# A change to a kernel

A Trainium2 kernel in Tile for eight cores. Each change is traced through the code before it is run; then its result is given, and at the end why.

## The inputs

From the reference program:

~~~python
D_MODEL = 1024
BATCH = 1
SEQ = 256
DEPTH = 2
CHUNK = 64
Q_BLOCK = 128
SPARSE_Q_BLOCK = 64
D_MIX = D_MODEL
D_A = D_MIX // 2
D_B = D_MIX - D_A
HEAD_DIM = 64
A_HEADS = D_A // HEAD_DIM
B_HEADS = D_B // (2 * HEAD_DIM)
B_VDIM = 2 * HEAD_DIM
IDX_HEADS = 4
IDX_DIM = 64
TOPK_MAX = 256
ROPE_THETA = 500000.0
ROT_DIM = HEAD_DIM // 4
EPS = 1e-6
D_PLE = 256
NEG_INF = -1e30
D_IN = 3 * D_A + IDX_HEADS * IDX_DIM + IDX_DIM + IDX_HEADS + D_A + 4 * D_B
kernel_name = "hybrid_dsa_diffattn_sandwich_ple"
_drawn_inputs = setup_float32
def setup_float32(seed: int = 0) -> dict:
    key = jax.random.key(0)
    ks = jax.random.split(key, 14)
    f32 = jnp.float32
    def nrm(k, shape, scale):
        return jax.random.normal(k, shape, f32) * scale
    return {
        "x": nrm(ks[0], (BATCH, SEQ, D_MODEL), 1.0),
        "p": nrm(ks[1], (DEPTH, BATCH, SEQ, D_PLE), 1.0),
        "pre_norm_g": 1.0 + nrm(ks[2], (DEPTH, D_MODEL), 0.02),
        "w_in": nrm(ks[3], (DEPTH, D_MODEL, D_IN), D_MODEL ** -0.5),
        "w_out": nrm(ks[4], (DEPTH, D_MIX, D_MODEL), D_MIX ** -0.5),
        "post_norm_g": 1.0 + nrm(ks[5], (DEPTH, D_MODEL), 0.02),
        "lambda_q1": nrm(ks[6], (DEPTH, HEAD_DIM), 0.1),
        "lambda_k1": nrm(ks[7], (DEPTH, HEAD_DIM), 0.1),
        "lambda_q2": nrm(ks[8], (DEPTH, HEAD_DIM), 0.1),
        "lambda_k2": nrm(ks[9], (DEPTH, HEAD_DIM), 0.1),
        "subln_g": 1.0 + nrm(ks[10], (DEPTH, B_VDIM), 0.02),
        "w_ple_gate": nrm(ks[11], (DEPTH, D_MODEL, D_MODEL), D_MODEL ** -0.5),
        "w_ple_proj": nrm(ks[12], (DEPTH, D_PLE, D_MODEL), D_PLE ** -0.5),
        "ple_norm_g": 1.0 + nrm(ks[13], (DEPTH, D_MODEL), 0.02),
    }
def setup_float32(seed=0):
    import zlib
    import numpy as np
    out = dict(_drawn_inputs(seed))
    spreads = {}
    factors = {}
    for name, (base, spread) in spreads.items():
        noise = np.random.default_rng([zlib.crc32(name.encode()), seed]).standard_normal(out[name].shape)
        drawn = base * np.exp(spread * noise) if base else spread * noise
        out[name] = __import__('jax').numpy.asarray(drawn.astype(out[name].dtype))
    for name, factor in factors.items():
        out[name] = (out[name] * factor).astype(out[name].dtype)
    return out
def setup_inputs():
    return {k: jnp.asarray(v).astype(jnp.bfloat16) for k, v in setup_float32(0).items()}
~~~

## The kernel

This version passes the check below.

~~~python
import contextlib
import math
import numpy as np
import ml_dtypes
from concourse import mybir
import concourse.bass as bass
G8 = [list(range(8))]
F16, BF, F32, F32R = mybir.dt.float16, mybir.dt.bfloat16, mybir.dt.float32, mybir.dt.float32r
AF = mybir.ActivationFunctionType
OP = mybir.AluOpType
AX = mybir.AxisListType
NB = ml_dtypes.bfloat16
EPS = 1e-6
KP = [2 * (i % 4) + i // 4 for i in range(8)]
HEADS = (0, 2, 1, 3)
def input_shard_spec():
    eight = ("core_a", "core_b", "hbm")
    return {"x": (None, eight, None), "p": (None, None, eight, None)}
FILL = {
    "start": (8, 0), "gain": (6, 0), "hO": (2, 2), "zi": (4, 4), "sc": (6, 4), "rl": (0, 2), "hT": (1, 1),
    "gS": (3, 1), "tB": (4, 4), "tB1": (1, 4), "oB": (6, 3), "tA": (0, 4), "tA1": (1, 2), "oA1": (1, 1), "oA": (4, 0), "om": (0, 0), "y": (0, 0),
    "e": (12, 6), "u": (8, 0),
}
def _tables():
    h = lambda a: np.ascontiguousarray(a.astype(np.float16)).view(np.uint16)
    b = lambda a: np.ascontiguousarray(a.astype(NB)).view(np.uint16)
    pos = np.arange(256, dtype=np.float64)
    inv = 500000.0 ** (-np.arange(0, 16, 2, dtype=np.float64) / 16)
    ang = inv[:, None] * pos[None, :]
    cos = np.ones((64, 256)); sin = np.zeros((64, 256))
    cos[0:8] = cos[8:16] = np.cos(ang)
    sin[0:8] = sin[8:16] = np.sin(ang)
    cos2 = np.concatenate([cos, cos], 0); sin2 = np.concatenate([sin, sin], 0)
    rot = np.zeros((128, 128))
    for o in (0, 64):
        for j in range(8):
            rot[o + j + 8, o + j] = -1.0
            rot[o + j, o + j + 8] = 1.0
    p = np.arange(128)
    blk = (p[:, None] % 32 == p[None, :] % 32) / 1024.0
    sel4 = (p[:, None] % 32 == np.arange(32)[None, :]) * 1.0
    selg = (p[:, None] == p[None, :] // 32) * 1.0
    first = np.concatenate([h(np.eye(128)), h(blk), h(rot), h(sel4)], 1)
    later = np.concatenate([h(cos2), h(sin2)], 1)[0:16]
    per, adms = [], []
    for r in range(8):
        own = 32 * r + np.arange(32)
        j = np.arange(256)
        adm = np.where(j < 64 * (r // 2 + 1), -j * 2.0 ** -66, -1e30)[None] * np.ones((32, 1))
        adms.append(b(adm))
        sb = (p[:, None] < 64) * (p[None, :] == 64 * (r % 2) + p[:, None]) * 1.0
        sa = (p[:, None] >= 64) * (p[None, :] == 64 * (r % 2) + p[:, None] - 64) * 1.0
        per.append(np.concatenate([h(np.tile(cos2[:, own], 3)), h(np.tile(sin2[:, own], 3)), h(sb), h(sa)], 1))
    return first, h(selg)[0:4], later, np.stack(per), np.stack(adms)
def kernel(tc, ins, outs):
    nc = tc.nc
    pid = nc.partition_id()
    V, S, P, T, D = nc.vector, nc.scalar, nc.gpsimd, nc.tensor, nc.sync
    t_first, t_selg, t_later, t_per, t_adm = _tables()
    c_first = nc.inline_tensor(t_first, name="c_first")
    c_selg = nc.inline_tensor(t_selg, name="c_selg")
    c_later = nc.inline_tensor(t_later, name="c_later")
    c_per = nc.inline_tensor(t_per, name="c_per")
    c_adm = nc.inline_tensor(t_adm, name="c_adm")
    U16 = mybir.dt.uint16
    with contextlib.ExitStack() as st:
        cp = st.enter_context(tc.sbuf_pool(name="const", bufs=1))
        wp = st.enter_context(tc.sbuf_pool(name="weights", bufs=2))
        sp = st.enter_context(tc.sbuf_pool(name="work", bufs=1))
        pp = st.enter_context(tc.psum_pool(name="ps", bufs=6))
        wpp = st.enter_context(tc.psum_pool(name="warm", bufs=1))
        spp = st.enter_context(tc.psum_pool(name="sps", bufs=1))
        st.enter_context(tc.manual_schedule())
        def ps(shape, dt, name):
            return pp.tile(shape, dt, name=name, tag="ps")
        loads, win = [], [4]
        def load(out, in_):
            i = D.dma_start(out=out, in_=in_)
            loads.append(i)
            if len(loads) > win[0]:
                tc.add_manual_dep(i.ins, loads[-1 - win[0]].ins.name, mybir.DependencyInfo(
                    mybir.DependencyClass.Sync, mybir.DependencyReason.DATA), reason="window")
        x0 = cp.tile([128, 256], BF, name="x0")
        D.dma_start(out=x0[:], in_=ins["x"][0].rearrange("r (g c) -> g r c", g=4))
        CF = cp.tile([128, 416], U16, name="CF")
        S.preload_act_table_set("natural_log_exp_and_others")
        D.dma_start(out=CF[:], in_=c_first[:])
        PER = cp.tile([128, 448], U16, name="PER")
        S.dma_start(out=PER[:], in_=c_per[bass.ds(pid, 1)].rearrange("o p f -> (o p) f"))
        ADMt = cp.tile([32, 256], U16, name="ADMt")
        S.dma_start(out=ADMt[:], in_=c_adm[bass.ds(pid, 1)].rearrange("o p f -> (o p) f"))
        CL = cp.tile([128, 512], U16, name="CL")
        GR = cp.tile([4, 6, 256], BF, name="GR")
        SG4 = cp.tile([4, 128], U16, name="SG4")
        P.dma_start(out=SG4[:], in_=c_selg[:])
        for i, n in enumerate(("pre_norm_g", "post_norm_g", "ple_norm_g")):
            P.dma_start(out=GR[:, 2 * i:2 * i + 2, :], in_=ins[n][:, :].rearrange("l (g c) -> g l c", g=4))
        prow = cp.tile([32, 2, 256], BF, name="prow")
        P.dma_start(out=prow[:], in_=ins["p"][:, 0].rearrange("l r c -> r l c"))
        sgr = cp.tile([2, 128], BF, name="sgr")
        P.dma_start(out=sgr[:], in_=ins["subln_g"][:, :])
        lamr = cp.tile([1, 4, 128], BF, name="lamr")
        for i, n in enumerate(("lambda_q1", "lambda_k1", "lambda_q2", "lambda_k2")):
            P.dma_start(out=lamr[:, i, :], in_=ins[n][:, :].rearrange("l d -> (l d)").unsqueeze(0))
        W = [{}, {}]
        marks = {}
        def hold(mark, inst):
            if mark in marks:
                tc.add_manual_dep(marks[mark].ins, inst.ins.name, mybir.DependencyInfo(
                    mybir.DependencyClass.Sync, mybir.DependencyReason.DATA), reason="hold")
        def load_idx(l):
            w_in = ins["w_in"][l].rearrange("(a p) n -> p a n", p=128)
            d = W[l]
            d["idx"] = wp.tile([128, 8, 324], BF, name="w_idx")
            for a, b in ((0, 3), (3, 6), (6, 8)):
                load(d["idx"][:, a:b], w_in[:, a:b, 1536:1860])
        def load_ab(l):
            w_in = ins["w_in"][l].rearrange("(a p) n -> p a n", p=128)
            d = W[l]
            d["ab"] = wp.tile([128, 8, 2, 128], BF, name="w_ab")
            for j in (1, 0):
                load(d["ab"][:, :, j, 0:64], w_in[:, :, bass.ds(pid * 64 + 512 * j, 64)])
                load(d["ab"][:, :, j, 64:128], w_in[:, :, bass.ds(pid * 64 + (2372 + 512 * j), 64)])
        def load_vg(l):
            w_in = ins["w_in"][l].rearrange("(a p) n -> p a n", p=128)
            d = W[l]
            d["v"] = wp.tile([128, 8, 192], BF, name="w_v")
            hv = (pid // 2) * 128
            d["gt"] = wp.tile([128, 8, 2, 64], BF, name="w_gt")
            load(d["gt"][:, :, 0, :], w_in[:, :, bass.ds(pid * 64 + 3908, 64)])
            load(d["gt"][:, :, 1, :], w_in[:, :, bass.ds(pid * 64 + 1860, 64)])
            n = 2 if l else 4
            for a in range(0, 8, n):
                load(d["v"][:, a:a + n, 0:128], w_in[:, a:a + n, bass.ds(hv + 3396, 128)])
                marks[l, "v", a] = loads[-1]
            load(d["v"][:, :, 128:192], w_in[:, :, bass.ds(pid * 64 + 1024, 64)])
            marks[l, "v", 8] = loads[-1]
        def halves(l, name, j, t, src):
            for i in range(2):
                load(t[:, j, 512 * i:512 * i + 512], src[128 * j:128 * j + 128, 512 * i:512 * i + 512])
                marks[l, name, j, i] = loads[-1]
        def load_rest(l):
            win[0] = 6
            d = W[l]
            d["o"] = wp.tile([128, 8, 1024], BF, name="w_o")
            for j in (4, 5, 6, 7, 0, 1, 2, 3):
                halves(l, "o", j, d["o"], ins["w_out"][l])
            d["g"] = wp.tile([128, 8, 1024], BF, name="w_g")
            for j in KP:
                halves(l, "g", j, d["g"], ins["w_ple_gate"][l])
            d["pr"] = wp.tile([128, 2, 1024], BF, name="w_pr")
            for j in range(2):
                load(d["pr"][:, j], ins["w_ple_proj"][l][128 * j:128 * j + 128])
                marks[l, "pr", j] = loads[-1]
            win[0] = 4
        load_idx(0)
        load_ab(0)
        load_vg(0)
        load_rest(0)
        load_idx(1)
        load_ab(1)
        win[0] = 6
        load_vg(1)
        load_rest(1)
        f = lambda t, a, b: t[:, a:b].bitcast(F16)
        idh, BLK, ROT = f(CF, 0, 128), f(CF, 128, 256), f(CF, 256, 384)
        SEL4, SELG = f(CF, 384, 416), SG4[:].bitcast(F16)
        COS, SIN = f(CL, 0, 256), f(CL, 256, 512)
        SELH = idh[0:64, 0:64]
        PC, PSN = f(PER, 0, 96), f(PER, 96, 192)
        ADM = ADMt[:].bitcast(BF)
        SB, SA = f(PER, 192, 320), f(PER, 320, 448)
        wsrc = cp.tile([128, 512], BF, name="wsrc")
        V.memset(wsrc[:], 0.5)
        wps_ = wpp.tile([128, 512], F32, name="wps_")
        def warm(site, l=0):
            for _ in range(FILL[site][l]):
                T.matmul(wps_[:, 0:256], wsrc[:, 0:128], wsrc[:, 0:256], start=True, stop=True)
        warm("start")
        eps = cp.tile([128, 1], F32, name="eps")
        V.memset(eps[:], EPS)
        c40 = cp.tile([128, 1], F32, name="c40")
        V.memset(c40[:], 40.0)
        cone = cp.tile([128, 1], F32, name="cone")
        V.memset(cone[:], 1.0)
        one1 = cp.tile([1, 128], F32, name="one1")
        V.memset(one1[:], 1.0)
        BLK32 = cp.tile([128, 128], F32R, name="BLK32")
        V.tensor_copy(BLK32[:], BLK)
        V.memset(CL[:, 0:256].bitcast(F16), 1.0)
        V.memset(CL[:, 256:512].bitcast(F16), 0.0)
        ONE32 = cp.tile([128, 128], F32R, name="ONE32")
        V.tensor_scalar(ONE32[:], BLK, 0.0, 1.0 / 1024, OP.mult, OP.add)
        CMt = cp.tile([128, 128], BF, name="CMt")
        P.memset(CMt[:], 0.0)
        P.memset(CMt[0:64, 64:128], -1e30)
        ONt = cp.tile([128, 128], BF, name="ONt")
        P.memset(ONt[:], 1.0)
        CM, ONES = CMt[:], ONt[:]
        junk = sp.tile([128, 256], BF, name="junk")
        junkV = sp.tile([128, 256], F32, name="junkV")
        def sqsum(src, name, dt=F32R, eng=S):
            s = sp.tile([128, 1], dt, name=name + "_s")
            with nc.allow_low_precision(reason="sums are in float32, stored with 11 mantissa bits"):
                if eng is S:
                    S.activation(junk[:, 0:src.shape[1]], src, AF.Square, accum_out=s[:])
                else:
                    V.tensor_tensor_reduce(out=junkV[:, 0:src.shape[1]], in0=src, in1=src, scale=1.0, scalar=0.0, op0=OP.mult, op1=OP.add, accum_out=s[:])
            return s
        def rstd(parts, name):
            m = ps([128, 1], F32, name + "_m")
            for i, s in enumerate(parts):
                T.matmul(m[:], BLK32[:], s[:], start=(i == 0), stop=(i == len(parts) - 1))
            r = sp.tile([128, 1], F32, name=name + "_r")
            S.activation(r[:], m[:], AF.Ln, bias=eps[:])
            S.activation(r[:], r[:], AF.Exp, scale=-0.5)
            return r
        def to_T(src16, name, eng=V):
            t = ps([128, 2, 128], F16, name + "_p")
            d = sp.tile([128, 8, 32], F16, name=name)
            for b in range(2):
                T.transpose(t[:, b, :], src16[:, 128 * b:128 * b + 128], idh)
            (S.copy if eng is S else V.tensor_copy)(d[:].rearrange("p a r -> p (a r)"), t[:].rearrange("p a r -> p (a r)"))
            return d
        def rowmm(out, lhs, w, start, stop, c0=0):
            n = out.shape[1]
            for j in range(4):
                T.matmul(out[32 * j:32 * j + 32, :], lhs, w[:, 256 * j + c0:256 * j + c0 + n], start=start, stop=stop, skip_group_check=True)
        def send(cc, i, dst, src, kind, pat):
            inc = cc.remote_dma_broadcast_einops(dst, src, remote_sem=cc.sems[i], **{kind: pat})
            cc.wait_inc(cc.sems[i], inc, acquire=[dst])
        GP = cp.tile([128, 6, 256], BF, name="GP")
        def gains(i):
            t = ps([128, 2, 256], F32, "gps")
            T.matmul(t[:].rearrange("p a b -> p (a b)"), SELG, GR[:, 2 * i:2 * i + 2, :].rearrange("p a b -> p (a b)"), start=True, stop=True)
            return t
        pT = cp.tile([128, 4, 32], F16, name="pT")
        nlam = cp.tile([128, 2], F32, name="nlam")
        sg = cp.tile([128, 2], F32, name="sg")
        def setup():
            lp = cp.tile([1, 2, 128], F32, name="lp")
            lr = lamr[:].rearrange("o (a b) d -> o a b d", b=2)
            V.tensor_tensor(lp[:], lr[:, :, 0, :], lr[:, :, 1, :], OP.mult)
            ls = cp.tile([1, 4], F32, name="ls")
            V.tensor_reduce(ls[:], lp[:].rearrange("o a (l d) -> o (a l) d", d=64), AX.X, OP.add)
            S.activation(ls[:], ls[:], AF.Exp)
            return ls
        def setup_pe(ls):
            t = ps([128, 32 * 4 + 6], F32, "pps")
            for k in range(4):
                T.matmul(t[:, 32 * k:32 * k + 32], prow[:, k // 2, 128 * (k % 2):128 * (k % 2) + 128], idh[0:32, 0:32], start=(k == 0), stop=True, skip_group_check=True)
            T.matmul(t[:, 128:130], sgr[:], idh[0:2, 0:2], start=False, stop=True, skip_group_check=True)
            T.matmul(t[:, 130:134], one1[:], ls[:], start=False, stop=True, skip_group_check=True)
            S.copy(pT[:].rearrange("p a b -> p (a b)"), t[:, 0:128])
            ts = cp.tile([128, 6], F32, name="ts6")
            S.copy(ts[:], t[:, 128:134])
            P.tensor_tensor(nlam[:], ts[:, 4:6], ts[:, 2:4], OP.subtract)
            for l in range(2):
                li = 0.8 - 0.6 * math.exp(-0.3 * l)
                P.tensor_scalar(nlam[:, l:l + 1], nlam[:, l:l + 1], -li, None, OP.add)
                P.tensor_scalar(sg[:, l:l + 1], ts[:, l:l + 1], 1.0 - li, None, OP.mult)
        xR, u16 = x0, None
        for l in range(2):
            w = W[l]
            x16 = sp.tile([128, 256], F16, name="x16")
            hT = sp.tile([128, 8, 8, 32], F16, name="hT")
            kiA = sp.tile([128, 8, 32], F16, name="kiA")
            c1x = contextlib.ExitStack()
            c1 = []
            def open_rows():
                c1.append(c1x.enter_context(tc.collective(replica_groups=G8, shared_outs=[hT[:], kiA[:]], sems=2)))
            def send_rows():
                send(c1[0], 0, hT[:].rearrange("p s k r -> p s (k r)"), hO[:].rearrange("p k r -> p (k r)"), "repeat", "R p f -> S p R f")
            s = sqsum(xR[:], "rx", F32 if l else F32R)
            P.tensor_copy(x16[:], xR[:])
            if l == 0:
                r = rstd([s], "rx")
                for o in (0, 64):
                    S.dma_start(out=CL[o:o + 16, :], in_=c_later[:])
                t0 = gains(0)
                V.tensor_copy(GP[:, 0], t0[:, 0])
                warm("gain")
                h16 = sp.tile([128, 256], F16, name="h16")
                V.scalar_tensor_tensor(h16[:], xR[:], r[:], GP[:, 0], OP.mult, OP.mult)
                hO = to_T(h16, "hO")
                uO = hO
                warm("hO")
            else:
                uO = to_T(u16, "uO")
                sd = sp.tile([128, 32], F32R, name="sd")
                V.tensor_scalar(sd[:], SEL4, s[:], None, OP.mult)
                warm("hO", 1)
            zk = ps([128, 32], F32, "zk")
            zq = ps([128, 2, 32], F32, "zq")
            zrk = ps([128, 32], F32, "zrk")
            zrq = ps([128, 64], F32, "zrq")
            zi16 = sp.tile([128, 96], F16, name="zi16")
            def zq_part(j):
                for k in range(8):
                    T.matmul(zq[:, j, :], w["idx"][:, KP[k], 128 * j:128 * j + 128], uO[:, k, :], start=(j == 0 and k == 0), stop=(k == 7), skip_group_check=True)
            for k in range(8):
                for j in range(2):
                    T.matmul(zk[64 * j:64 * j + 64, :], w["idx"][:, KP[k], 256:320], uO[:, k, :], start=(k == 0), stop=(k == 7), skip_group_check=True)
            S.copy(zi16[:, 64:96], zk[:])
            if l == 1:
                rm = ps([128, 32], F32, "rm")
                T.matmul(rm[:], ONE32[:], sd[:], start=True, stop=True)
                T.matmul(zrk[:], ROT, zi16[:, 64:96], start=True, stop=True)
                rT = sp.tile([128, 32], F32, name="rT")
                S.activation(rT[:], rm[:], AF.Ln, bias=eps[:])
                S.activation(rT[:], rT[:], AF.Exp, scale=-0.5)
                zq_part(0)
            else:
                zq_part(0)
                T.matmul(zrk[:], ROT, zi16[:, 64:96], start=True, stop=True)
            zq_part(1)
            S.copy(zi16[:, 0:64], zq[:].rearrange("p a b -> p (a b)"))
            warm("zi", l)
            T.matmul(zrq[:], ROT, zi16[:, 0:64], start=True, stop=True)
            wps = ps([128, 1], F32, "wps")
            for k in range(8):
                for i, hd in enumerate(HEADS):
                    T.matmul(wps[32 * i:32 * i + 32, :], uO[:, k, :], w["idx"][:, KP[k], 320 + hd:321 + hd], start=(k == 0), stop=(k == 7), skip_group_check=True)
            qk = sp.tile([128, 96], F16, name="qk")
            ti = sp.tile([128, 96], F16, name="ti")
            ts = sp.tile([128, 96], F16, name="ts")
            V.tensor_tensor(ti[:, 64:96], zi16[:, 64:96], PC[:, 64:96], OP.mult)
            V.tensor_tensor(ts[:, 64:96], zrk[:], PSN[:, 64:96], OP.mult)
            V.tensor_tensor(qk[:, 64:96], ts[:, 64:96], ti[:, 64:96], OP.add)
            if l == 1:
                hold((1, "v", 4), V.tensor_tensor(qk[:, 64:96], qk[:, 64:96], rT[:], OP.mult))
            open_rows()
            send(c1[0], 1, kiA[:], qk[:, 64:96], "repeat", "R p f -> S p R f")
            if l == 1:
                hO = sp.tile([128, 8, 32], F16, name="hO")
                V.tensor_tensor(hO[:], uO[:], rT[:].unsqueeze(1).broadcast_to((128, 8, 32)), OP.mult)
            send_rows()
            c1x.close()
            if l == 0:
                ls = setup()
            V.tensor_tensor(ti[:, 0:64], zi16[:, 0:64], PC[:, 0:64], OP.mult)
            V.tensor_tensor(ts[:, 0:64], zrq[:], PSN[:, 0:64], OP.mult)
            V.tensor_tensor(qk[:, 0:64], ts[:, 0:64], ti[:, 0:64], OP.add)
            W4 = sp.tile([128, 32], F16, name="W4")
            V.tensor_scalar(W4[:], SEL4, wps[:], None, OP.mult)
            xT16 = to_T(x16, "xT16", S)
            if l == 0:
                V.tensor_copy(GP[:, 1], t0[:, 1])
            mkA = sp.tile([64, 8, 128], BF, name="mkA")
            rB = sp.tile([128, 8, 64], F16, name="rB")
            rA = sp.tile([128, 8, 32], F16, name="rA")
            c2x = contextlib.ExitStack()
            cc = c2x.enter_context(tc.collective(replica_groups=G8, shared_outs=[mkA[:], rB[:], rA[:]], sems=3))
            warm("sc", l)
            sc = [ps([128, 256], F32, f"sc{i}") for i in range(2)]
            for i, hd in enumerate(HEADS):
                q = 64 * (hd % 2)
                T.matmul(sc[i // 2][32 * i:32 * i + 32, :], qk[q:q + 64, 32 * (hd // 2):32 * (hd // 2) + 32], kiA[q:q + 64].rearrange("p s r -> p (s r)"),
                         start=True, stop=True, skip_group_check=True)
            rl = sp.tile([128, 256], F16, name="rl")
            S.activation(rl[0:64], sc[0][0:64], AF.Relu, scale=0.125)
            V.tensor_scalar(rl[64:128], sc[1][64:128], 0.125, 0.0, OP.mult, OP.max)
            s_ps = spp.tile([128, 256], F32, name="s_ps", tag="long")[0:64, 0:128]
            for j in range(2):
                T.matmul(s_ps[32 * j:32 * j + 32, :], idh[0:32, 0:32], ADM[:, 128 * j:128 * j + 128], start=True, stop=False, skip_group_check=True)
            if l == 0:
                for i in (1, 2):
                    t = gains(i)
                    S.copy(GP[:, 2 * i:2 * i + 2], t[:])
            warm("rl", l)
            for j in range(2):
                T.matmul(s_ps[32 * j:32 * j + 32, :], W4[:], rl[:, 128 * j:128 * j + 128], start=False, stop=True, skip_group_check=True)
            hTk = lambda k: hT[:, :, k, :]
            z, z16, r16, rm_, ro = {}, {}, {}, {}, {}
            rts, vps = [], []
            def proj(j):
                z[j] = ps([128, 256], F32, f"z{j}")
                for k in range(8):
                    T.matmul(z[j][:], w["ab"][:, KP[k], j, :], hTk(k), start=(k == 0), stop=(k == 7))
                    if j == 0 and k == 4:
                        rot(1)
                z16[j] = sp.tile([128, 256], F16, name=f"z16_{j}")
                S.activation(z16[j][:], z[j][:], AF.Copy, scale=0.125 if j == 0 else 1.0)
                rm_[j] = sp.tile([128, 256], F16, name=f"ra{j}")
                P.tensor_tensor(rm_[j][:], z16[j][:], COS, OP.mult)
            def rot(j):
                if not rts:
                    rts.append(ps([128, 2, 256], F32, "rt"))
                rt = rts[0][:, j]
                T.matmul(rt, ROT, z16[j][:], start=True, stop=True)
                r16[j] = sp.tile([128, 256], F16, name=f"r16_{j}")
                S.copy(r16[j][:], rt)
                if j:
                    rmul(1)
            def rmul(j):
                (P if j else V).tensor_tensor(r16[j][:], r16[j][:], SIN, OP.mult)
            def radd(j):
                ro[j] = sp.tile([128, 256], F16, name=f"ro{j}")
                (P if j else V).tensor_tensor(ro[j][:], rm_[j][:], r16[j][:], OP.add)
            if l == 0:
                setup_pe(ls)
            warm("hT", l)
            proj(1)
            proj(0)
            zg = ps([128, 256], F32, "zg")
            for k in range(8):
                T.matmul(zg[:], w["gt"][:, KP[k]].rearrange("p a b -> p (a b)"), hTk(k), start=(k == 0), stop=(k == 7))
                if k == 3:
                    rot(0)
            radd(1)
            sgm = sp.tile([128, 256], F32, name="sgm")
            sg16 = sp.tile([128, 256], F16, name="sg16")
            S.activation(sgm[:], zg[:], AF.Relu, bias=c40[:])
            S.activation(sgm[:], sgm[:], AF.Exp, scale=-1.0, bias=c40[:])
            S.activation(sgm[:], sgm[:], AF.Ln, bias=cone[:])
            S.activation(sg16[:], sgm[:], AF.Exp, scale=-1.0)
            vt = []
            def values(b):
                if not vps:
                    vps.append(ps([128, 2, 192], F32, "vp"))
                vp = vps[0][:, b]
                for k in range(8):
                    for c in range(4):
                        T.matmul(vp[32 * c:32 * c + 32], hT[:, 4 * b + c, k, :], w["v"][:, KP[k], :], start=(k == 0), stop=(k == 7), skip_group_check=True)
                vt.append((sp.tile([128, 192], F16, name=f"v{b}"), vp))
            def vcopy(b):
                S.copy(vt[b][0][:], vt[b][1])
                vt[b] = vt[b][0]
            values(0)
            lB, lA, nmB = [], [], []
            def logits():
                qr, kr = ro[0], ro[1]
                for b in range(2):
                    t = ps([128, 128 * (b + 1)], F32, f"lB{b}")
                    lB.append(t[:])
                    T.matmul(lB[b][:, 128 * b:128 * b + 128], idh, CM, start=True, stop=False, skip_group_check=True)
                    T.matmul(lB[b], qr[64:128, 128 * b:128 * b + 128], kr[64:128, 0:128 * b + 128], start=False, stop=True, skip_group_check=True)
                for b in range(2):
                    t = ps([128, 128 * (b + 1)], F32, f"lA{b}")
                    lA.append(t[:])
                    T.matmul(lA[b], qr[0:64, 128 * b:128 * b + 128], kr[0:64, 0:128 * b + 128], start=True, stop=False, skip_group_check=True)
                values(1)
            def smax(lg, name, b):
                nm = sp.tile([128, 1], F32, name=f"{name}_n{b}")
                i = V.tensor_reduce(nm[:], lg[b], AX.X, OP.max, negate=True)
                if l == 1 and name == "sA":
                    pass
                return nm
            def radd0():
                radd(0)
                logits()
            def maxB(b):
                nmB.append(smax(lB, "sB", b))
            steps = [lambda: rmul(0), radd0, lambda: maxB(0), lambda: maxB(1)]
            at = [12, 13, 16, 18]
            def between(i):
                while at and at[0] <= i:
                    at.pop(0)
                    steps.pop(0)()
            v64 = sp.tile([64, 64], F32, name="v64")
            s1 = sp.tile([64, 128], F32, name="s1")
            for j in range(8):
                src = s_ps if j == 0 else s1[:]
                V.max(out=v64[:, 8 * j:8 * j + 8], in_=src)
                between(2 * j)
                if j < 7:
                    V.match_replace(out=s1[:], in_to_replace=v64[:, 8 * j:8 * j + 8], in_values=src, imm_value=-3e38)
                    between(2 * j + 1)
            vb = sp.tile([64, 64], F32, name="vb")
            V.tensor_copy(vb[0:32], v64[32:64, ::-1])
            V.tensor_copy(vb[32:64], v64[0:32, ::-1])
            between(15)
            V.tensor_tensor(vb[:], vb[:], v64[:], OP.max)
            between(16)
            thr = sp.tile([64, 1], F32, name="thr")
            V.tensor_reduce(thr[:], vb[:], AX.X, OP.min)
            between(17)
            mk = sp.tile([64, 128], BF, name="mk")
            hold((1, "g", KP[0]) if l else None, V.tensor_scalar(mk[:], s_ps, thr[:], -1e30, OP.is_lt, OP.mult))
            send(cc, 0, mkA[:], mk[:], "repeat", "R p f -> S p R f")
            between(18)
            silu = sp.tile([128, 256], F16, name="silu")
            def sexp(lg, nm, name, b):
                e = sp.tile([128, b + 1, 128], F16, name=f"{name}_e{b}")
                sm = sp.tile([128, 1], F32, name=f"{name}_s{b}")
                S.activation(e[:].rearrange("p a b -> p (a b)"), lg[b], AF.Exp, bias=nm[b][:], accum_out=sm[:])
                return e, sm
            def sscale(es, name, tiles, b):
                e, sm = es[b]
                rs = sp.tile([128, 1], F32, name=f"{name}_r{b}")
                V.reciprocal(rs[:], sm[:])
                V.tensor_scalar(e[:], e[:], rs[:], None, OP.mult)
                warm({"sB0": "tB", "sB1": "tB1", "sA0": "tA", "sA1": "tA1"}[name + str(b)], l)
                for j in range(b + 1):
                    T.transpose(tiles[b][:, j, :], e[:, j, :], idh)
            esB = [sexp(lB, nmB, "sB", b) for b in range(2)]
            vcopy(0)
            gS = ps([128, 2, 256], F32, "gS")
            tBt = ps([128, 3, 128], F16, "tB")
            tB = [tBt[:, 0:1], tBt[:, 1:3]]
            eB = [sp.tile([128, b + 1, 128], F16, name=f"eB{b}") for b in range(2)]
            mS = sp.tile([128, 8, 64], F16, name="mS")
            GA = sp.tile([128, 256], F16, name="GA")
            def gates():
                for i, sel in enumerate((SB, SA)):
                    T.matmul(gS[:, i], sel, silu[:], start=(i == 0), stop=True, skip_group_check=True)
                if l == 0:
                    gate_copy()
            def gate_copy():
                S.copy(mS[:, :, 32:64], gS[:, 0].rearrange("p (s r) -> p s r", s=8))
            def mask():
                for b in range(2):
                    for j in range(b + 1):
                        for rr in range(4):
                            T.matmul(lA[b][32 * rr:32 * rr + 32, 128 * j:128 * j + 128], SELH[:, 32 * j:32 * j + 32], mkA[:, 4 * b + rr, :],
                                     start=False, stop=True, skip_group_check=True)
            sscale(esB, "sB", tB, 0)
            S.copy(eB[0][:], tB[0])
            vcopy(1)
            if l == 0:
                V.tensor_tensor(silu[:], sg16[:], zg[:], OP.mult)
                gates()
                sscale(esB, "sB", tB, 1)
                S.copy(eB[1][:], tB[1])
                mask()
            else:
                sscale(esB, "sB", tB, 1)
                V.tensor_tensor(silu[:], sg16[:], zg[:], OP.mult)
                S.copy(eB[1][:], tB[1])
                mask()
                gates()
            oB = ps([128, 2, 128], F32, "oB")
            for b in range(2):
                for j in range(b + 1):
                    T.matmul(oB[:, b], vt[j][:, 0:128], eB[b][:, j, :], start=(b == 0), stop=(j == b), skip_group_check=True)
            g1S = sp.tile([128, 256], F32, name="g1S")
            g1 = None
            def g1_part(ks):
                for k in ks:
                    rowmm(g1, xT16[:, k, :], w["g"][:, KP[k]], k == 0, k == 7)
            warm("oB", l)
            if l == 1:
                g1 = spp.tile([128, 256], F32, name="g1", tag="long")
            nmA = [smax(lA, "sA", b) for b in range(2)]
            esA = [sexp(lA, nmA, "sA", 0)]
            if l == 1:
                gate_copy()
            esA.append(sexp(lA, nmA, "sA", 1))
            hold((1, "g", KP[3]) if l else None, V.tensor_copy(mS[:, :, 0:32], oB[:].rearrange("p b (s r) -> p (b s) r", s=4)))
            send(cc, 1, rB[:], mS[:], "rearrange", "R p S f -> S p R f")
            S.copy(GA[:], gS[:, 1])
            tA = [ps([128, b + 1, 128], F16, f"sA_t{b}") for b in range(2)]
            for b in range(2):
                sscale(esA, "sA", tA, b)
            eA = [sp.tile([128, b + 1, 128], F16, name=f"eA{b}") for b in range(2)]
            S.copy(eA[0][:], tA[0][:])
            (S.copy if l else V.tensor_copy)(eA[1][:], tA[1][:])
            rBv = rB[:].rearrange("p (j c) f -> p c j f", c=2)
            dB = sp.tile([128, 4, 32], F16, name="dB")
            def diff():
                V.scalar_tensor_tensor(dB[:], rBv[:, 1, :, 0:32], nlam[:, l:l + 1], rBv[:, 0, :, 0:32], OP.mult, OP.add)
            sq = sp.tile([128, 128], BF, name="sqB")
            oA = [ps([128, 128], F32, f"oA{b}") for b in range(2)]
            mA = sp.tile([128, 8, 32], F16, name="mA")
            for b in range(2):
                if b == 1:
                    warm("oA1", l)
                for j in range(b + 1):
                    for c in range(2):
                        T.matmul(oA[b][64 * c:64 * c + 64, :], vt[j][:, 128:192], eA[b][:, j, :], start=(j == 0), stop=(j == b), skip_group_check=True)
                if l and b == 0:
                    diff()
                    V.tensor_tensor(sq[:], dB[:].rearrange("p a b -> p (a b)"), dB[:].rearrange("p a b -> p (a b)"), OP.mult)
                i = V.tensor_tensor(mA[:, 4 * b:4 * b + 4].rearrange("p s r -> p (s r)"), GA[:, 128 * b:128 * b + 128], oA[b][:], OP.mult)
                if b == 0:
                    if l == 0:
                        diff()
                    else:
                        hold((1, "g", KP[5], 0), i)
            warm("oA", l)
            send(cc, 2, rA[:], mA[:], "rearrange", "R p S f -> S p R f")
            c2x.close()
            if l == 0:
                S.activation(sq[:], dB[:].rearrange("p a b -> p (a b)"), AF.Square)
            dG = sp.tile([128, 4, 32], F16, name="dG")
            for c in range(2):
                V.tensor_tensor(dG[64 * c:64 * c + 64], dB[64 * c:64 * c + 64], rBv[64 * c:64 * c + 64, c, :, 32:64], OP.mult)
            om = ps([128, 128], F32, "om")
            T.matmul(om[:], ONES, sq[:], start=True, stop=True)
            orr = sp.tile([128, 4, 32], F32, name="orr")
            S.activation(orr[:].rearrange("p a b -> p (a b)"), om[:], AF.Ln, bias=eps[:], scale=1.0 / 128)
            S.activation(orr[:], orr[:], AF.Exp, scale=-0.5)
            if l == 0:
                g1 = spp.tile([128, 256], F32, name="g1", tag="long")
                g1_part(range(4))
            else:
                g1_part(range(4))
                warm("om", l)
            warm("y", l)
            cs = [slice(0, 128), slice(128, 256)]
            y = [ps([128, 128], F32, f"y{i}") for i in range(2)]
            mB = sp.tile([128, 4, 32], F16, name="mB")
            rAp = sp.tile([128, 4, 32], F16, name="rAp")
            rAv = rA[:].rearrange("p (j c) f -> p c j f", c=2)
            def y_part(a, first):
                if a:
                    V.tensor_tensor(rAp[:], rAv[:, 0], rAv[:, 1], OP.add)
                else:
                    V.scalar_tensor_tensor(mB[:], dG[:], sg[:, l:l + 1], orr[:], OP.mult, OP.mult)
                for i in range(2):
                    for k in range(4):
                        rowmm(y[i], (rAp if a else mB)[:, k, :], w["o"][:, k if a else 4 + k], first and k == 0, not first and k == 3, 128 * i)
            y_part(0, True)
            y_part(1, False)
            yg = sp.tile([128, 256], F16, name="yg")
            ygP = [ps([128, 128], F16, f"ygP{i}") for i in range(2)]
            ygT = [sp.tile([128, 4, 32], F16, name=f"ygT{i}") for i in range(2)]
            sy = []
            for i, c in enumerate(cs):
                V.tensor_tensor(yg[:, c], y[i][:], GP[:, 2 + l, c], OP.mult)
                sy.append(sqsum(y[i][:], f"ry{i}"))
            g1_part(range(4, 5))
            for i, c in enumerate(cs):
                T.transpose(ygP[i][:], yg[:, c], idh)
                V.tensor_copy(ygT[i][:].rearrange("p a r -> p (a r)"), ygP[i][:])
                if i == 0:
                    g1_part(range(5, 6))
            r = rstd(sy, "ry")
            g2 = [ps([128, 128], F32, f"g2{i}") for i in range(2)]
            def g2_part(ks, halves=(0, 1)):
                for i in halves:
                    for k in ks:
                        rowmm(g2[i], ygT[k // 4][:, k % 4, :], w["g"][:, KP[k]], k == 0, k == 7, 128 * i)
            g2_part(range(4))
            g1_part(range(6, 7))
            g2_part(range(4, 7), (0,))
            g1_part(range(7, 8))
            for c in cs:
                S.copy(g1S[:, c], g1[:, c])
            g2_part(range(7, 8), (0,))
            g2_part(range(4, 8), (1,))
            e = [sp.tile([128, 128], F32, name=f"e{i}") for i in range(2)]
            for i, c in enumerate(cs):
                ei = V.scalar_tensor_tensor(e[i][:], g2[i][:], r[:], g1S[:, c], OP.mult, OP.add)
            for i in range(2):
                S.activation(e[i][:], e[i][:], AF.Exp, scale=-1.0)
            for i in range(2):
                V.tensor_scalar(e[i][:], e[i][:], 1e18, 1.0, OP.min, OP.add)
            for i in range(2):
                S.activation(e[i][:], e[i][:], AF.Ln)
            ep = ps([128, 256], F32, "ep")
            for k in range(2):
                for j in range(4):
                    i = T.matmul(ep[32 * j:32 * j + 32, :], pT[:, 2 * l + k, :], w["pr"][:, k, 256 * j:256 * j + 256], start=(k == 0), stop=(k == 1), skip_group_check=True)
                    if k == 0 and j == 0:
                        tc.add_manual_dep(i.ins, ei.ins.name, mybir.DependencyInfo(
                            mybir.DependencyClass.Sync, mybir.DependencyReason.DATA), reason="after")
            x1 = sp.tile([128, 256], F32, name="x1")
            for i, c in enumerate(cs):
                V.scalar_tensor_tensor(x1[:, c], y[i][:], r[:], GP[:, 2 + l, c], OP.mult, OP.mult)
            P.tensor_tensor(x1[:], x1[:], xR[:], OP.add)
            if l == 0:
                x1g = sp.tile([128, 256], F32, name="x1g")
                P.tensor_tensor(x1g[:], x1[:], GP[:, 1], OP.mult)
            for i in range(2):
                S.activation(e[i][:], e[i][:], AF.Exp, scale=-1.0)
            warm("e", l)
            parts = []
            for i, c in enumerate(cs):
                V.tensor_tensor(e[i][:], e[i][:], ep[:, c], OP.mult)
                parts.append(sqsum(e[i][:], f"re{i}", eng=V if i else S))
            eg = sp.tile([128, 256], F32, name="eg")
            for i, c in enumerate(cs):
                V.tensor_tensor(eg[:, c], e[i][:], GP[:, 4 + l, c], OP.mult)
            if l == 0:
                egg = sp.tile([128, 256], F32, name="egg")
                V.tensor_tensor(egg[:], eg[:], GP[:, 1], OP.mult)
            r = rstd(parts, "re")
            if l == 0:
                warm("u")
                u16 = sp.tile([128, 256], F16, name="u16")
                V.scalar_tensor_tensor(u16[:], egg[:], r[:], x1g[:], OP.mult, OP.add)
            xR = sp.tile([128, 256], BF if l == 1 else F32, name=f"xR{l}")
            V.scalar_tensor_tensor(xR[:], eg[:], r[:], x1[:], OP.mult, OP.add)
        oall = cp.tile([128, 8, 256], BF, name="oall")
        ov = outs[0][0].rearrange("(s r) (g c) -> g r s c", r=32, g=4)
        with tc.collective(replica_groups=G8, shared_outs=[oall[:]], sems=4) as cc:
            for j in range(4):
                send(cc, j, oall[32 * j:32 * j + 32], xR[32 * j:32 * j + 32], "repeat", "R p f -> S p R f")
        for j in range(4):
            D.dma_start(out=ov[j], in_=oall[32 * j:32 * j + 32])
~~~

## The check

Each version is built for the chip and then run in the instruction-level simulator with its race detector on. The run must end, and the outputs must be finite and agree with the reference within bounds. A version can fail by a data race, a semaphore race, a deadlock, NaN or inf, wrong values, a read of memory that it has not written, or a refusal by the build. The simulator fills memory that was never written with NaN and refuses most reads of bytes that still belong to an earlier tile. Tile gives a tile its slot at its first write; tiles of one tag take their slots in the order in which the code first writes them, while other ready work may be reordered; a deadlock over slots is found when the kernel is built.

## Change 1, to the kernel above

~~~diff
--- before.py
+++ after.py
@@ -48,9 +48,8 @@
         j = np.arange(256)
         adm = np.where(j < 64 * (r // 2 + 1), -j * 2.0 ** -66, -1e30)[None] * np.ones((32, 1))
         adms.append(b(adm))
-        sb = (p[:, None] < 64) * (p[None, :] == 64 * (r % 2) + p[:, None]) * 1.0
-        sa = (p[:, None] >= 64) * (p[None, :] == 64 * (r % 2) + p[:, None] - 64) * 1.0
-        per.append(np.concatenate([h(np.tile(cos2[:, own], 3)), h(np.tile(sin2[:, own], 3)), h(sb), h(sa)], 1))
+        sel = (p[None, :] == 64 * (r % 2) + p[:, None] % 64) * 1.0
+        per.append(np.concatenate([h(np.tile(cos2[:, own], 3)), h(np.tile(sin2[:, own], 3)), h(sel)], 1))
     return first, h(selg)[0:4], later, np.stack(per), np.stack(adms)
 def kernel(tc, ins, outs):
     nc = tc.nc
@@ -85,7 +84,7 @@
         CF = cp.tile([128, 416], U16, name="CF")
         S.preload_act_table_set("natural_log_exp_and_others")
         D.dma_start(out=CF[:], in_=c_first[:])
-        PER = cp.tile([128, 448], U16, name="PER")
+        PER = cp.tile([128, 320], U16, name="PER")
         S.dma_start(out=PER[:], in_=c_per[bass.ds(pid, 1)].rearrange("o p f -> (o p) f"))
         ADMt = cp.tile([32, 256], U16, name="ADMt")
         S.dma_start(out=ADMt[:], in_=c_adm[bass.ds(pid, 1)].rearrange("o p f -> (o p) f"))
@@ -169,7 +168,7 @@
         SELH = idh[0:64, 0:64]
         PC, PSN = f(PER, 0, 96), f(PER, 96, 192)
         ADM = ADMt[:].bitcast(BF)
-        SB, SA = f(PER, 192, 320), f(PER, 320, 448)
+        SEL = f(PER, 192, 320)
         wsrc = cp.tile([128, 512], BF, name="wsrc")
         V.memset(wsrc[:], 0.5)
         wps_ = wpp.tile([128, 512], F32, name="wps_")
@@ -502,8 +501,8 @@
             mS = sp.tile([128, 8, 64], F16, name="mS")
             GA = sp.tile([128, 256], F16, name="GA")
             def gates():
-                for i, sel in enumerate((SB, SA)):
-                    T.matmul(gS[:, i], sel, silu[:], start=(i == 0), stop=True, skip_group_check=True)
+                for i in range(2):
+                    T.matmul(gS[:, i], SEL[64 * i:64 * i + 64, :], silu[64 * i:64 * i + 64, :], start=(i == 0), stop=True, skip_group_check=True)
                 if l == 0:
                     gate_copy()
             def gate_copy():
~~~

### Trace

**Step 1. The diff, hunk by hunk.**
- `_tables`: the two `[128,128]` matrices `sb` and `sa` become one `[128,128]` matrix `sel`. Each `per` entry loses 128 columns.
- `PER`: the tile goes from `[128, 448]` to `[128, 320]` U16, filled by the same DMA from `c_per`.
- Views: `SB` and `SA` give way to `SEL = f(PER, 192, 320)`.
- `gates()`: two matmuls with K=128 become two with K=64. They use partitions 0–63 and 64–127 of `SEL` and `silu`, and write `gS[:, 0]` and `gS[:, 1]` (tag `ps`). No semaphore or pool tag changes.

**Step 2. Table width and views.** `np.tile(cos2[:, own], 3)` is 32·3 = 96 columns, the sine part is 96 more, and `h(sel)` is 128. The total is 320, which equals the new `PER` width. `c_per[bass.ds(pid, 1)].rearrange("o p f -> (o p) f")` is `[128, 320]`, so the DMA shapes match. `PC` and `PSN` still take 0:96 and 96:192, and `SEL` takes 192:320, the last written column included. Only `gates()` named `SB` and `SA`, and it is rewritten. The bytes of `SEL` are written by the `S.dma_start(out=PER[:], ...)` at the start, under the same tile, before any read.

**Step 3. Are the selected values the same?** Take r=1. Old `sb` row 5 has its one at column 64+5 = 69; new row 5 has `64 + 5 % 64` = 69. Old `sa` row 70 has its one at 64+70−64 = 70; new row 70 has 64+6 = 70. The last row, 127, gives 64+63 = 127 both ways. For r=0, row 127 gives 63 both ways. Rows 0–63 of `sel` are thus the nonzero rows of `sb`, and rows 64–127 those of `sa`. The dropped rows were zero in the stationary operand, so the sums over 64 rows equal the old ones. The arithmetic is unchanged.

**Step 4. Operand legality.** For i=0 the stationary operand is `SEL[0:64, :]`, `[64,128]` F16, and the moving operand is `silu[0:64, :]`, `[64,256]` F16. For i=1 both start at partition 64. Contraction sizes agree at 64, both operands of each matmul start on the same partition, and 0 and 64 are permitted row positions. The output is 128 partitions by 256 fp32, 1 KiB per partition, inside a bank.

**Step 5. Accumulation bits.** `gS` is `[128, 2, 256]` F32: 2·256·4 = 2048 bytes, exactly one bank. The i=0 matmul has `start=True`, clears the written bits of the bank on all four quadrants, and writes columns 0–255. The i=1 matmul has `start=False`; columns 256–511 have clear bits, so it overwrites. If the two run in order, this is right: no stale sum and no unwritten column.

**Step 6. Do the two matmuls run in order?** Before, each used all 128 rows of the array, so the second could not occupy rows free of the first. Now i=0 sits in row tile 0–63 and i=1 in row tile 64–127, with all 128 output columns each. The Trainium skill's page "TensorE: Matmul & The Clock Gate" states that matmuls on distinct row groups run concurrently, starting about 4 ns apart. Each streams 256 columns, about 107 ns warm, so the two overlap nearly throughout. Completion in program order does not separate their writes: both deliver to the PSUM bank during the overlap.

**Step 7. What does that mean for the bank?** Both outputs lie in the bank of `gS`, on partitions 0–127, hence in every one of its quadrants. The columns are disjoint, 0–255 against 256–511, but that is no defence: "PSUM — Partial Sum Buffer" says different row tiles may not access the same bank at once, that software must synchronise them, and that two TensorE writes from different row tiles of one tiling mode into one bank × quadrant raise a collision at four or more fp32 columns per matmul. Here each has 256.

**Step 8. Does some line put a wait between them?** In `gates()` the loop body is one `T.matmul`; nothing stands between i=0 and i=1. At l=0 `gate_copy()` follows both, and at l=1 it is called after `nmA`, again later. Both matmuls read `silu`, written by one `V.tensor_tensor(silu[:], sg16[:], zg[:], OP.mult)`, so the second has no later dependency that would delay it. Tile gives two TensorE instructions on one tile queue order only, and that does not cover row tiles. No `add_manual_dep` names either matmul. The suspicion stays open and becomes the finding: an unordered pair on one bank.

**Step 9. Does the rest of the kernel do this already?** The score loop has K=64 at q=0 and q=64. With `HEADS = (0, 2, 1, 3)`, i=0,1 give hd 0 and 2, q=0, into `sc[0]`; i=2,3 give hd 1 and 3, q=64, into `sc[1]`. Each row tile has its own bank. `lB` mixes a K=128 matmul with a K=64 one at rows 64–127, which share rows. `lA` takes rows 0–63 for `qr[0:64]` and for `SELH`/`mkA`. In `setup_pe`, K is 32, 2 and 1, all starting at row 0. None of these pairs disjoint row tiles in one bank; only the changed `gS` pair does.

**Step 10. Weighing.** The table, views, widths, values and written bits close. The remaining fault is met at layer 0 in `gates()`, on every core, and again at layer 1: two matmuls from row tiles 0–63 and 64–127 write the bank of `gS` with nothing ordering them. The numbers would be right if they were serial, so the forecast is a PSUM bank conflict reported as a race, rather than wrong values or a build refusal. The doubt left is whether the race detector covers TensorE against itself.

Verdict before the run: it fails with a data race (chance of passing: 10 in 100).

### Result

The version failed with a data race.

~~~text
concourse.bass_interp.WorkerRaceCondition: Worker process crashed during simulation: 1 (exit code 1), 2 (exit code 1), 3 (exit code 1), 4 (exit code 1), 5 (exit code 1), 6 (exit code 1), 7 (exit code 1), 8 (exit code 1)
Worker 1 raised bass_rust.PsumBankConflict: PSUM bank conflict (core 0): PE WRITE(gS_645) and the earlier PE WRITE(gS_645) both use PSUM bank 5, partitions 0-31, and nothing orders them: the earlier instruction is PE instruction #432 and engine PE is only synchronized with PE instructions through #352. PSUM collision: two Tensor Engine matmuls from different row tiles (stationary operands at SBUF partitions 0 and 64, tiling mode 64x128) write the same PSUM bank quadrant (partitions 0-127 and 0-127) without ordering. The PE array runs different row tiles of one tiling mode concurrently; on trn2 [cut]
Prior Instruction I-662 :  PE Matmult wait:S[Activation_88]>=22 out=[dt.float32@gS_645_set:[[512, 128], [1, 256]]] in=[dt.float16@silu_637_set:[[256, 64], [1, 256]], dt.float16@PER_126_set+192:[[320, 64], [1, 128]]] start_tensor_calc=True stop_tensor_calc=True tile_size=(64, 128) tile_position=(0, 0) ldweights=False  layer=timed_kernel
Current Instruction I-663 :  PE Matmult out=[dt.float32@gS_645_set+256:[[512, 128], [1, 256]]] in=[dt.float16@silu_637_set+16384:[[256, 64], [1, 256]], dt.float16@PER_126_set+20672:[[320, 64], [1, 128]]] start_tensor_calc=False stop_tensor_calc=True tile_size=(64, 128) tile_position=(64, 0) ldweights=False  update:S[PE_88]+=2 layer=timed_kernel
Prior Instruction Traceback:
File "kernel.py", line 521, in kernel
gates()
File "kernel.py", line 505, in gates
T.matmul(gS[:, i], SEL[64 * i:64 * i + 64, :], silu[64 * i:64 * i + 64, :], start=(i == 0), stop=True, skip_group_check=True)
~~~

## Trying a fix

Steps 6 to 8 found it: I-662 and I-663 are the two `gates()` matmuls, tile positions (0, 0) and (64, 0), both writing `gS_645`, bank 5, unordered. Separate banks, as `sc` has, remove the overlap and keep the K=64 selector; both then need `start=True`.

~~~diff
--- before.py
+++ after.py
@@ -495,5 +495,5 @@
             esB = [sexp(lB, nmB, "sB", b) for b in range(2)]
             vcopy(0)
-            gS = ps([128, 2, 256], F32, "gS")
+            gS = [ps([128, 256], F32, f"gS{i}") for i in range(2)]
             tBt = ps([128, 3, 128], F16, "tB")
             tB = [tBt[:, 0:1], tBt[:, 1:3]]
@@ -503,9 +503,9 @@
             def gates():
                 for i in range(2):
-                    T.matmul(gS[:, i], SEL[64 * i:64 * i + 64, :], silu[64 * i:64 * i + 64, :], start=(i == 0), stop=True, skip_group_check=True)
+                    T.matmul(gS[i][:], SEL[64 * i:64 * i + 64, :], silu[64 * i:64 * i + 64, :], start=True, stop=True, skip_group_check=True)
                 if l == 0:
                     gate_copy()
             def gate_copy():
-                S.copy(mS[:, :, 32:64], gS[:, 0].rearrange("p (s r) -> p s r", s=8))
+                S.copy(mS[:, :, 32:64], gS[0][:].rearrange("p (s r) -> p s r", s=8))
             def mask():
                 for b in range(2):
@@ -548,5 +548,5 @@
             hold((1, "g", KP[3]) if l else None, V.tensor_copy(mS[:, :, 0:32], oB[:].rearrange("p b (s r) -> p (b s) r", s=4)))
             send(cc, 1, rB[:], mS[:], "rearrange", "R p S f -> S p R f")
-            S.copy(GA[:], gS[:, 1])
+            S.copy(GA[:], gS[1][:])
             tA = [ps([128, b + 1, 128], F16, f"sA_t{b}") for b in range(2)]
             for b in range(2):
~~~

Two live tiles never share a bank, so the row tiles write apart. The new risk is one more `ps` slot out of six. At layer 0's `gates()` the live tiles are `lA0`, `lA1`, `tB` and both gates, five; `zg`, `vp` and `lB` are read out by then. At `oB`, `tB` has been copied away, so it is again five, and both `lA` tiles are released before `tA`. A slot deadlock is unlikely; values are unchanged. Chance of passing: 90 in 100.

The patched version was refused by the build.

~~~text
(Matmult: I-297)Source Kernel "test_kernel:timed_kernel"File "kernel.py",line 212 [INTERNAL_ERROR] [NCC_IXCG864] ISA check failed - Please open a support ticket at https:/issues/new. You may also be able to obtain more information using the 'XLA_IR_DEBUG' and 'XLA_HLO_DEBUG' environment variables.
~~~

### A second try, on top of the first

The first fault is gone: no PSUM conflict is reported, and a build refusal that it hid shows now. The message gives I-297 at line 212 and names no rule. Counting from line 505, which the race report gave for the `gates()` matmul, line 212 is `T.matmul(m[:], BLK32[:], s[:], ...)` in `rstd`. Neither change 1 nor the first patch edits it. Its stationary operand is a `[128, 128]` F32R tile and its moving operand a `[128, 1]` F32R sum, one column wide. The other F32R matmul, `ONE32` with `sd`, has 32 columns and is not named, so the refusal likely rests on the one-column float32r form; why the printed kernel got past it is not shown. The repair tried here drops that form. Plain F32 in `BLK32` and the sums does, as `one1` with `ls` does; all calls of `rstd` are covered.

~~~diff
--- before.py
+++ after.py
@@ -185,5 +185,5 @@
         one1 = cp.tile([1, 128], F32, name="one1")
         V.memset(one1[:], 1.0)
-        BLK32 = cp.tile([128, 128], F32R, name="BLK32")
+        BLK32 = cp.tile([128, 128], F32, name="BLK32")
         V.tensor_copy(BLK32[:], BLK)
         V.memset(CL[:, 0:256].bitcast(F16), 1.0)
@@ -199,5 +199,5 @@
         junk = sp.tile([128, 256], BF, name="junk")
         junkV = sp.tile([128, 256], F32, name="junkV")
-        def sqsum(src, name, dt=F32R, eng=S):
+        def sqsum(src, name, dt=F32, eng=S):
             s = sp.tile([128, 1], dt, name=name + "_s")
             with nc.allow_low_precision(reason="sums are in float32, stored with 11 mantissa bits"):
@@ -271,5 +271,5 @@
             def send_rows():
                 send(c1[0], 0, hT[:].rearrange("p s k r -> p s (k r)"), hO[:].rearrange("p k r -> p (k r)"), "repeat", "R p f -> S p R f")
-            s = sqsum(xR[:], "rx", F32 if l else F32R)
+            s = sqsum(xR[:], "rx")
             P.tensor_copy(x16[:], xR[:])
             if l == 0:
~~~

Both operands of every `rstd` matmul become F32 together, so no mixed pair arises, and the tile sizes stay 4 bytes per element: no space total, bank or slot moves. The sums keep more mantissa bits, so the values should stay within bounds. The two gate banks remain as patched. The doubt is the unnamed rule: if the refusal came from something other than the one-column F32R operand, it may return on this line or another. Chance of passing: 72 in 100.

The patched version passed the check.

The pass confirms that separate banks cure the conflict, with no added order; no chip run was made. The patch gives up one more `ps` slot and float32r in the `rstd` sums. Try 2's "The first fault is gone" came too early: its run was a build refusal, and only the pass shows it. That the conflict hid the refusal is not shown either: a version is built before it is simulated, and change 1 reached the simulator. Try 1's count of five at `oB` holds at layer 1; at layer 0 `gate_copy()` has already read `gS0` out, which leaves four. Its one-column rule is a guess: the printed kernel passes with that form. The three F32 hunks ended the refusal together; none was tested alone.

## Why change 1 failed

The deciding rule is on the Trainium skill's PSUM page and in the race message: two TensorE writes from different row tiles of one tiling mode must not meet in one bank × quadrant, and software has to keep them apart. In the passing kernel both gate matmuls contracted over 128 rows, so they shared the row tile and queue order sufficed.

A chip would be harmed: that page reports a collision error at four or more fp32 columns per matmul, and here there are 256.

The second fault is a refusal by the ISA check at the float32r matmul in `rstd`. The runs bear out that it goes when `BLK32` and the sums are F32. They do not give its rule: the printed kernel has the same one-column float32r matmul and passes, so that form alone does not explain the refusal, and what made it appear in the first patched version is not shown.

The trace in hindsight. The forecast was right for the changed version. Steps 6 to 8 decided it. Step 9 surveyed only some matmuls and left out `wps_` and others, but its conclusion is true: by the printed slices every matmul that it left out either contracts over all 128 partitions or starts at partition 0. The result settles the doubt in step 10: the detector does check TensorE against itself across row tiles. The build refusal appeared only after the first patch, at a line that the trace had no cause to visit, and the patched version passed. No step rested on left-out lines.

To carry over. When a change puts matmuls in different row tiles of one tiling mode, as by cutting a contraction into slices that start at different partitions, check that their outputs lie in different PSUM banks or different quadrants, or that a wait or an explicit drain orders the writes, because disjoint columns and TensorE queue order do not separate them.
